# A change to a kernel

A Trainium2 kernel in raw Bass for eight cores. Each change is traced through the code before it is run; then its result is given, and at the end why.

## The reference

~~~python
import jax, jax.numpy as jnp
from jax import lax
import numpy as np
D_MODEL = 1024
BATCH = 8
SEQ = 2048
DEPTH = 1
DEC_BATCH = 128
DEC_SEQ = 8
PAST_LEN = 16384
PAGE_SIZE = 128
D_A = D_MODEL
D_B = D_MODEL
K_A = 3
K_B = 31
PLE_DIM = 256
EPS = 1e-6
LN_EPS = 1e-5
SPLITS = [D_A, 2 * D_A, 3 * D_A, 4 * D_A,
          4 * D_A + D_B, 4 * D_A + 2 * D_B, 4 * D_A + 3 * D_B,
          4 * D_A + 3 * D_B + D_MODEL]
D_IN = 4 * D_A + 3 * D_B + 2 * D_MODEL
kernel_name = "hybrid_shortconv_conformer_conv_decoder_step"
def _rmsnorm(x, g):
    xf = x.astype(jnp.float32)
    y = xf * lax.rsqrt(jnp.mean(xf * xf, axis=-1, keepdims=True) + EPS)
    return (y * g.astype(jnp.float32)).astype(x.dtype)
def _layernorm(x, g, b):
    xf = x.astype(jnp.float32)
    mu = jnp.mean(xf, axis=-1, keepdims=True)
    xc = xf - mu
    var = jnp.mean(xc * xc, axis=-1, keepdims=True)
    y = xc * lax.rsqrt(var + LN_EPS) * g.astype(jnp.float32) + b.astype(jnp.float32)
    return y.astype(x.dtype)
def _causal_dwconv(x_ext, w):
    c = x_ext.shape[-1]
    return lax.conv_general_dilated(
        x_ext, w[:, None, :].astype(x_ext.dtype), window_strides=(1,), padding='VALID',
        dimension_numbers=('NWC', 'WIO', 'NWC'), feature_group_count=c)
def _layer(h, p, buf_a, buf_b, g_mix, w_in, w_conv_a, w_out_a, w_conv_b, b_conv_b,
           ln_g, ln_b, w_out_b, w_o, w_pe, g_ple, w_pg):
    u = _rmsnorm(h, g_mix)
    proj = jnp.einsum('ntd,de->nte', u, w_in)
    a_b, a_c, a_h, a_z, b_v, b_g, b_z, gate_a, gate_b = jnp.split(proj, SPLITS, axis=-1)
    s = a_c * a_h
    ext_a = jnp.concatenate([buf_a.astype(s.dtype), s], axis=1)
    ya = a_b * _causal_dwconv(ext_a, w_conv_a) * jax.nn.silu(a_z)
    ya = jnp.einsum('ntc,cd->ntd', ya, w_out_a)
    new_buf_a = ext_a[:, -(K_A - 1):]
    v = b_v * jax.nn.sigmoid(b_g)
    ext_b = jnp.concatenate([buf_b.astype(v.dtype), v], axis=1)
    c = _causal_dwconv(ext_b, w_conv_b) + b_conv_b
    yb = jax.nn.silu(_layernorm(c, ln_g, ln_b)) * jax.nn.silu(b_z)
    yb = jnp.einsum('ntc,cd->ntd', yb, w_out_b)
    new_buf_b = ext_b[:, -(K_B - 1):]
    m = jax.nn.sigmoid(gate_a) * ya + jax.nn.sigmoid(gate_b) * yb
    h = h + jnp.einsum('ntd,de->nte', m, w_o)
    pe = jnp.einsum('ntp,pd->ntd', p.astype(h.dtype), w_pe)
    pg = jax.nn.sigmoid(jnp.einsum('ntd,de->nte', _rmsnorm(h, g_ple), w_pg))
    h = h + pg * pe
    return h, new_buf_a, new_buf_b
def setup_inputs(seed: int = 0) -> dict:
    key = jax.random.key(seed)
    ks = jax.random.split(key, 24)
    f32 = jnp.float32
    def nrm(k, shape, scale):
        return jax.random.normal(k, shape, f32) * scale
    return {
        "x_prompt": nrm(ks[0], (BATCH, SEQ, D_MODEL), 1.0),
        "x_sample": nrm(ks[1], (DEC_BATCH, DEC_SEQ, D_MODEL), 1.0),
        "state_conv_a": nrm(ks[2], (DEPTH, DEC_BATCH, K_A - 1, D_A), 1.0),
        "state_conv_b": nrm(ks[3], (DEPTH, DEC_BATCH, K_B - 1, D_B), 0.5),
        "p_prompt": nrm(ks[4], (DEPTH, BATCH, SEQ, PLE_DIM), 1.0),
        "p_sample": nrm(ks[5], (DEPTH, DEC_BATCH, DEC_SEQ, PLE_DIM), 1.0),
        "g_mix": 1.0 + nrm(ks[6], (DEPTH, D_MODEL), 0.02),
        "w_in": nrm(ks[7], (DEPTH, D_MODEL, D_IN), D_MODEL ** -0.5),
        "w_conv_a": nrm(ks[8], (DEPTH, K_A, D_A), K_A ** -0.5),
        "w_out_a": nrm(ks[9], (DEPTH, D_A, D_MODEL), D_A ** -0.5),
        "w_conv_b": nrm(ks[10], (DEPTH, K_B, D_B), K_B ** -0.5),
        "b_conv_b": nrm(ks[11], (DEPTH, D_B), 0.02),
        "ln_g": 1.0 + nrm(ks[12], (DEPTH, D_B), 0.02),
        "ln_b": nrm(ks[13], (DEPTH, D_B), 0.02),
        "w_out_b": nrm(ks[14], (DEPTH, D_B, D_MODEL), D_B ** -0.5),
        "w_o": nrm(ks[15], (DEPTH, D_MODEL, D_MODEL), D_MODEL ** -0.5),
        "w_pe": nrm(ks[16], (DEPTH, PLE_DIM, D_MODEL), PLE_DIM ** -0.5),
        "g_ple": 1.0 + nrm(ks[17], (DEPTH, D_MODEL), 0.02),
        "w_pg": nrm(ks[18], (DEPTH, D_MODEL, D_MODEL), D_MODEL ** -0.5),
        "g_final": 1.0 + nrm(ks[19], (D_MODEL,), 0.02),
    }
def reference(x_prompt, x_sample, state_conv_a, state_conv_b, p_prompt, p_sample,
              g_mix, w_in, w_conv_a, w_out_a, w_conv_b, b_conv_b, ln_g, ln_b,
              w_out_b, w_o, w_pe, g_ple, w_pg, g_final):
    n_p = x_prompt.shape[0]
    hp, hs = x_prompt, x_sample
    na_p, nb_p, na_s, nb_s = [], [], [], []
    for i in range(DEPTH):
        lw = (g_mix[i], w_in[i], w_conv_a[i], w_out_a[i], w_conv_b[i], b_conv_b[i],
              ln_g[i], ln_b[i], w_out_b[i], w_o[i], w_pe[i], g_ple[i], w_pg[i])
        za = jnp.zeros((n_p, K_A - 1, D_A), hp.dtype)
        zb = jnp.zeros((n_p, K_B - 1, D_B), hp.dtype)
        hp, ba, bb = _layer(hp, p_prompt[i], za, zb, *lw)
        na_p.append(ba)
        nb_p.append(bb)
        hs, sa, sb = _layer(hs, p_sample[i], state_conv_a[i], state_conv_b[i], *lw)
        na_s.append(sa)
        nb_s.append(sb)
    y_prompt = _rmsnorm(hp, g_final)
    y_sample = _rmsnorm(hs, g_final)
    return (y_prompt, y_sample, jnp.stack(na_p), jnp.stack(nb_p), jnp.stack(na_s), jnp.stack(nb_s))
~~~

## The kernel

This version passes the check below. Parts that the changes do not touch are left out, as marked.

~~~python
import contextlib
import numpy as np
import concourse.bass as bass
import concourse.mybir as mybir
from concourse.bass_utils import run_bass_kernel_spmd
F32 = mybir.dt.float32
BF16 = mybir.dt.bfloat16
AF = mybir.ActivationFunctionType
ALU = mybir.AluOpType
D = 1024
NCH = 8
KB = 31
EPS = 1e-6
LN_EPS = 1e-5
NTOK = 2176
V_GMIX, V_GPLE, V_BCONV, V_LNG, V_LNB = 0, 8, 16, 24, 32
V_WCA = 40
NV = 64
NPH = 8
NBL = 256
NQ = 8
NLAG = 5
NWIN = 336
CHUNKS = [(0, 512), (512, 512), (1024, 512), (1536, 512), (2048, 128)]
class Sched:
# ... lines 26 to 32 left out
    def alias(self, new, old):
        got = set()
        for r in old:
            w = self.last_writer.get(r)
            if w is not None:
                got.add(w)
            got.update(self.readers.get(r, {}).values())
            got |= self.inherit.get(r, set())
        for r in new:
            self.inherit[r] = self.inherit.get(r, set()) | got
    def add(self, eng, fn, reads=(), writes=(), dma=None):
# ... lines 44 to 52 left out
        for r in writes:
            deps |= self.inherit.pop(r, set())
# ... lines 55 to 75 left out
        self.ops.append(dict(eng=eng, chan=chan, fn=fn, deps=keep, dma=dma, seq=seq,
# ... lines 77 to 80 left out
    def emit(self, final_wait_eng="sp"):
# ... lines 82 to 89 left out
        for o in ops:
            if o["signal"] and o["chan"] not in chans:
                chans.append(o["chan"])
        with contextlib.ExitStack() as st:
# ... lines 94 to 126 left out
            def _(e):
                run("pe", e)
            @block.scalar
            def _(e):
                run("act", e)
            @block.vector
            def _(e):
                run("dve", e)
            @block.gpsimd
            def _(e):
                run("pool", e)
            @block.sync
            def _(e):
                run("sp", e)
def build_program():
    nc = bass.Bass("TRN2", target_bir_lowering=False)
    def din(name, shape):
        return nc.dram_tensor(name, shape, F32, kind="ExternalInput").ap()
    def dout(name, shape):
        return nc.dram_tensor(name, shape, F32, kind="ExternalOutput").ap()
    x_d = din("x", [NTOK, D])
    pT_d = din("pT", [128, 2, NTOK])
    sa_d = din("sa", [128, NCH, 32])
    h8_d = din("h8", [NCH, 128, NQ, 80])
    sbh_d = din("sbh", [352, D])
    w_in = din("w_in", [72, 128, D])
    w_oa = din("w_oa", [8, 128, D])
    w_ob = din("w_ob", [8, 128, D])
    w_o = din("w_o", [128, NCH, D])
    w_pg = din("w_pg", [128, NCH, D])
    w_pe = din("w_pe", [128, 2, D])
    tw_d = din("tw", [128, NCH * NQ * NLAG * NPH])
    mask_d = din("mask", [128, 128])
    vecs_d = din("vecs", [128, NV])
    gfin_d = din("gfin", [128, D])
    ident_d = din("ident", [128, 128])
    y_d = dout("y", [NTOK, D])
    ncap_d = dout("nca_p", [128, NCH * 2])
    ncbp_d = dout("ncb_p", [128, NCH * 32])
    ncas_d = dout("nca_s", [128, NCH * 32])
    ncbs_new_d = dout("ncb_s_new", [128, NCH * 128])
# ... lines 168 to 174 stand in the diff
        SIZE = 229344 - BASE
        st.enter_context(nc.sbuf_tensor("arena", [128, SIZE - 64], mybir.dt.uint8))
        size_of = {F32: 4, BF16: 2}
        def at(name, shape, dt, off):
            n = size_of[dt]
            for s in shape[1:]:
                n *= s
            assert off % 32 == 0 and off + n <= SIZE - 64, (name, off, n)
            return nc.alloc_sbuf_tensor_at("t_" + name, shape, dt, offset=BASE + off)
        cur = [0]
        def take(n):
            o = cur[0]
            cur[0] += (n + 31) // 32 * 32
            return o
        def sb(name, shape, dt):
            n = size_of[dt]
            for s in shape[1:]:
                n *= s
            return at(name, shape, dt, take(n))
        o_uT = [take(8 * n * 2) for _, n in CHUNKS]
        uT = [at(f"uT{i}", [128, NCH, n], BF16, o_uT[i]) for i, (_, n) in enumerate(CHUNKS)]
        o_cb = take(NCH * NTOK * 4)
        cb = at("cb", [128, NCH, NTOK], F32, o_cb)
        cbb = cb.bitcast(BF16)
        vecs = sb("vecs", [128, NV], F32)
        idb = sb("idb", [128, 128], BF16)
        onesf = sb("onesf", [128, 128], F32)
        mask = sb("mask", [128, 128], BF16)
        mhalf = sb("mhalf", [128, 1], F32)
        epsc = sb("epsc", [128, 1], F32)
        o_hista = cur[0]
        hista = sb("hista", [128, NCH, 32], F32)
        ssq = sb("ssq", [128, 64], F32)
        msq = sb("msq", [128, 64], F32)
        rsd = sb("rsd", [128, 64], F32)
        vkeep = sb("vkeep", [128, NCH, 32], F32)
        vkeep_s = sb("vkeep_s", [128, NCH, 128], F32)
        skeep = sb("skeep", [128, NCH, 2], F32)
        skeep_s = sb("skeep_s", [128, NCH, 32], F32)
        o_acc = take(2 * NTOK * 4)
        accs = at("accs", [128, NTOK], F32, o_acc)
        accq = at("accq", [128, NTOK], F32, o_acc + NTOK * 4)
        wo_t = at("wo_t", [128, NCH, D], BF16, o_acc)
        NRING = 8
        ring = [sb(f"ring{i}", [128, NCH, 128], BF16) for i in range(NRING)]
        NTMP = 8
        tmp = [sb(f"tmp{i}", [128, 512], F32) for i in range(NTMP)]
# ... lines 222 to 228 stand in the diff
        NC8 = 4
# ... lines 230 to 237 stand in the diff
        sx = sb("sx", [128, 10, NBL], F32)
        sxf = sx.rearrange("p a m -> p (a m)")
        sexts = sb("sexts", [128, 160], F32)
        bzh = sb("bzh", [128, 512], F32)
        SX_RES = [f"sx{si}" for si in range(4)] + ["sxh", "sextsh", "sextsn", "bzh"]
        assert cur[0] <= o_X + 5120 + 4096 + 5440
        o_ya = cur[0]
        yaT = sb("yaT", [128, NCH, NTOK], BF16)
        YA_RES = [f"ya{j}_{si}" for j in range(NCH) for si in range(5)]
        cur[0] = max(cur[0], o_s2end)
        o_r4 = o_cb + 4 * NTOK * 4
        NXS = 6
        xs1 = [at(f"x1{i}", [128, D], F32, o_r4 + 4096 * i) for i in range(NXS)]
        NXB = 4
        xb1 = [at(f"xb1{i}", [128, D], BF16, o_r4 + 4096 * NXS + 2048 * i) for i in range(NXB)]
        X1_RES = [f"x1{i}" for i in range(NXS)] + [f"xb1{i}" for i in range(NXB)]
        wpg_t = at("wpg_t", [128, NCH, D], BF16, o_uT[0])
        A = [at(f"A{i}", [128, D], F32, o) for i, o in enumerate((o_uT[2], o_uT[2] + 4096, o_ya))]
        xb = [at(f"xb{i}", [128, D], BF16, o_uT[3] + 2048 * i) for i in range(2)]
        u2T = [at(f"u2T{i}", [128, NCH, 128], BF16, o_uT[3] + 4096 + 2048 * i) for i in range(2)]
        xs = [at(f"xs{i}", [128, D], F32, o) for i, o in enumerate((o_X, o_X + 4096, o_ya + 4096))]
        wpe_t = at("wpe_t", [128, 2, D], BF16, o_X + 8192)
        B = [at(f"B{i}", [128, D], F32, o_ya + 4096 * (2 + i)) for i in range(2)]
        yt = [at(f"yt{i}", [128, D], F32, o_ya + 4096 * (4 + i)) for i in range(2)]
        gfin = at("gfin", [128, D], F32, o_ya + 4096 * 6)
        pT = [at(f"pT{i}", [128, 2, 128], BF16, o_hista + 512 * i) for i in range(2)]
        ps = st.enter_context(nc.psum_tensor("ps", [128, 8, 512], F32))
        psb = ps.bitcast(BF16)
        S = Sched(nc)
        free_banks = list(range(8))
        def balloc():
            return free_banks.pop(0)
        def bfree(*bs):
            free_banks.extend(bs)
# ... lines 272 to 292 left out
        def sdma(out, in_, reads, writes, key):
            S.add("sp", lambda e: e.dma_start(out=out, in_=in_), reads=reads, writes=writes, dma=key)
        WL, WG = [], []
        def add_group(srcs):
            WG.append(list(range(len(WL), len(WL) + len(srcs))))
            for sap in srcs:
                WL.append((sap, len(WG) - 1))
# ... lines 300 to 308 left out
        for i, job in enumerate(late):
            weave.append(job)
            while n4 * len(late) < (i + 1) * len(s4_jobs) and n4 < len(s4_jobs):
                weave.append(s4_jobs[n4])
                n4 += 1
        seen = set()
        for kind, j, si in weave:
            if (kind, j) not in seen:
                seen.add((kind, j))
                add_group([wcol(2, j), wcol(1, j), wcol(3, j), wcol(0, j)] if kind == "a" else [wcol(6, j)])
# ... lines 319 to 324 left out
        def pump(maxn=8):
            n = 0
            while n < maxn and ring_free and wnext[0] < len(WL):
# ... lines 328 to 330 left out
                k = ring_free.pop(0)
# ... lines 332 to 338 left out
        def wdone(g):
            for t in WG[g]:
                ring_free.append(slot_of[t])
# ... lines 342 to 347 left out
        def proj(b, k_ring, si, o=0, n=None):
# ... lines 349 to 364 left out
        def vcol(off, j):
            return vecs[:, off + j:off + j + 1]
        TILES = [16] + list(range(16))
        def s1_load(i, reads=()):
            t = TILES[i]
            sdma(xs1[i % NXS][:], x_d[128 * t:128 * t + 128, :], reads, [f"x1{i % NXS}"], f"x1{i % NXS}")
# ... lines 371 to 375 left out
        sdma(vecs[:], vecs_d, [], ["vecs"], "vecs")
# ... lines 377 to 394 left out
        def s1_b(i):
# ... lines 396 to 403 left out
            S.add("dve", lambda e: e.tensor_tensor(
                out=uT[si][:, :, o:o + 128], in0=psb[:, b, :].rearrange("p (k t) -> p k t", t=128),
                in1=vecs[:, V_GMIX:V_GMIX + 8].unsqueeze(2).to_broadcast([128, NCH, 128]), op=ALU.mult),
                reads=[f"ps{b}", "vecs"], writes=[f"uT{t}"])
            bfree(b)
        vst_ctr = [0]
        vst_of = {}
        s2w = {}
        def vsd_store(j):
            pdma(vsd[j], vkeep_s[:, j, :], [f"vkeep_s{j}"], [f"vsd{j}"], f"vsd{j % 4}")
        def s2_proj(j, si, o=0, n=None):
            off, full = CHUNKS[si]
            n = n or full
            if j not in s2w:
                s2w[j] = wgroup()
            g, (kg, kv) = s2w[j]
            bg, bv = balloc(), balloc()
            proj(bg, kg, si, o, n)
            proj(bv, kv, si, o, n)
            tg = talloc()
            S.add("act", lambda e: e.activation(out=tmp[tg][:, 0:n], in_=ps[:, bg, 0:n], func=AF.Sigmoid),
                  reads=[f"ps{bg}"], writes=[f"tmp{tg}"])
            if si < 4:
                if o == 0:
                    vst_of[j, si] = vst_ctr[0] % NVST
                    vst_ctr[0] += 1
                q = vst_of[j, si]
                S.add("dve", lambda e: e.tensor_tensor(out=vst[q][:, o:o + n], in0=ps[:, bv, 0:n], in1=tmp[tg][:, 0:n],
                                                       op=ALU.mult),
                      reads=[f"ps{bv}", f"tmp{tg}"], writes=[f"vst{q}"])
                w = min(n, NBL)
                a0, a1 = (off + o + n - 1) // NBL - (n // w - 1), (off + o + n) // NBL
                if a1 > a0:
                    S.add("dve", lambda e: e.tensor_tensor(
                        out=vkeep[:, j, 4 * a0:4 * a1].rearrange("p (a m) -> p a m", m=4),
# ... lines 439 to 445 stand in the diff
                                                       op=ALU.mult),
                      reads=[f"ps{bv}", f"tmp{tg}"], writes=[f"vkeep_s{j}"])
                if j >= 4:
                    vsd_store(j)
            bfree(bg, bv)
# ... lines 451 to 464 stand in the diff
            S.add("dve", lambda e: e.tensor_tensor(
                out=Wp[w].rearrange("p a (c b) -> p a c b", b=NPH),
                in0=mask.rearrange("p (c b) -> p c b", b=NPH).unsqueeze(1).to_broadcast([128, 4 * NLAG, 16, NPH]),
                in1=tw[:, c0:c0 + 4 * NLAG, :].unsqueeze(2).to_broadcast([128, 4 * NLAG, 16, NPH]), op=ALU.mult),
                reads=["tw", "mask"], writes=[f"Wp{w}"])
        c8_ctr = [0]
        def conv_half(j, hh):
            s, w = j % 2, (2 * j + hh) % NWP
            for pr in range(2):
                b0, b1 = balloc2()
                for u, b in enumerate((b0, b1)):
                    qq = 2 * pr + u
                    q = 4 * hh + qq
                    for d in range(NLAG):
# ... lines 479 to 485 stand in the diff
                S.add("act", lambda e, b0=b0, b1=b1, x=x: e.activation(out=c8[x][:], in_=two(b0, b1, 0, NBL),
                                                                       func=AF.Copy),
                      reads=[f"ps{b0}", f"ps{b1}"], writes=[f"c8{x}"])
                S.add("act", lambda e, b0=b0, b1=b1, q0=q0: e.activation(out=c8s[s][:, q0:q0 + 2, :],
# ... lines 490 to 497 stand in the diff
        def w_next(k):
# ... lines 499 to 534 stand in the diff
                for b, a, nm in ((b1, accs, "accs"), (b2, accq, "accq")):
                    S.add("pe", lambda e, b=b, a=a, off=off, n=n: e.matmul(
                        ps[:, b, 0:n], lhsT=onesf[:], rhs=a[:, off:off + n], start=True, stop=True),
                        reads=["onesf", f"{nm}{si}"], writes=[f"ps{b}"])
                S.add("dve", lambda e, b1=b1, off=off, n=n: e.tensor_scalar(
                    out=accs[:, off:off + n], in0=ps[:, b1, 0:n], scalar1=1.0 / D, scalar2=None, op0=ALU.mult),
                    reads=[f"ps{b1}"], writes=[f"accs{si}"])
                tv = talloc()
                S.add("dve", lambda e, off=off, n=n, tv=tv: e.tensor_tensor(
                    out=tmp[tv][:, 0:n], in0=accs[:, off:off + n], in1=accs[:, off:off + n], op=ALU.mult),
                    reads=[f"accs{si}"], writes=[f"tmp{tv}"])
                S.add("dve", lambda e, b2=b2, off=off, n=n, tv=tv: e.scalar_tensor_tensor(
                    out=accq[:, off:off + n], in0=ps[:, b2, 0:n], scalar=1.0 / D, in1=tmp[tv][:, 0:n],
                    op0=ALU.mult, op1=ALU.subtract),
                    reads=[f"ps{b2}", f"tmp{tv}"], writes=[f"accq{si}"])
                bfree(b1, b2)
            for si, (off, n) in enumerate(CHUNKS):
                S.add("act", lambda e, off=off, n=n: e.activation(
                    out=accq[:, off:off + n], in_=accq[:, off:off + n], func=AF.Ln, bias=epsc[:, 0:1]),
                    reads=[f"accq{si}", "epsc"], writes=[f"accq{si}"])
                S.add("act", lambda e, off=off, n=n: e.activation(
                    out=accq[:, off:off + n], in_=accq[:, off:off + n], func=AF.Exp, scale=-0.5),
                    reads=[f"accq{si}"], writes=[f"accq{si}"])
            for si, (off, n) in enumerate(CHUNKS):
                S.add("dve", lambda e, off=off, n=n: e.scalar_tensor_tensor(
                    out=accs[:, off:off + n], in0=accs[:, off:off + n], scalar=-1.0, in1=accq[:, off:off + n],
                    op0=ALU.mult, op1=ALU.mult),
                    reads=[f"accs{si}", f"accq{si}"], writes=[f"accs{si}"])
        def taps(j, si, tz_ap, tz_res):
            off, n = CHUNKS[si]
            if si < 4:
                tp = [sxf[:, off + NBL * k:off + NBL * k + n] for k in range(3)]
                rr = ["sxh", "sx0"] if si == 0 else [f"sx{si - 1}", f"sx{si}"]
            else:
                tp = [sexts[:, 16 * k:16 * k + 128] for k in range(3)]
                rr = ["sextsh", "sextsn"]
            t2 = talloc()
            S.add("dve", lambda e: e.tensor_scalar(
                out=tmp[t2][:, 0:n], in0=tp[0], scalar1=vecs[:, V_WCA + 3 * j:V_WCA + 3 * j + 1], scalar2=None,
                op0=ALU.mult), reads=rr + ["vecs"], writes=[f"tmp{t2}"])
            for k in (1, 2):
                S.add("dve", lambda e, k=k: e.scalar_tensor_tensor(
                    out=tmp[t2][:, 0:n], in0=tp[k], scalar=vecs[:, V_WCA + 3 * j + k:V_WCA + 3 * j + k + 1],
                    in1=tmp[t2][:, 0:n], op0=ALU.mult, op1=ALU.add),
                    reads=rr + ["vecs", f"tmp{t2}"], writes=[f"tmp{t2}"])
            S.add("dve", lambda e: e.tensor_tensor(out=yaT[:, j, off:off + n], in0=tmp[t2][:, 0:n], in1=tz_ap,
                                                   op=ALU.mult),
                  reads=[f"tmp{t2}", tz_res], writes=[f"ya{j}_{si}"])
        s3w = {}
        def s3_job(j, si):
# ... lines 585 to 588 left out
            bh, bc, bz, bb = [balloc() for _ in range(4)]
# ... lines 590 to 595 left out
                  reads=[f"ps{bh}"], writes=[f"tmp{th}"])
            if si < 4:
                sdst, sres = sxf[:, 512 + off:512 + off + n], f"sx{si}"
            else:
                S.add("pool", lambda e: e.tensor_copy(out=sexts[:, 0:32], in_=hista[:, j, :]),
                      reads=["hista"], writes=["sextsh"])
                sdst, sres = sexts[:, 32:160], "sextsn"
            S.add("dve", lambda e: e.tensor_tensor(out=sdst, in0=ps[:, bc, 0:n], in1=tmp[th][:, 0:n], op=ALU.mult),
                  reads=[f"ps{bc}", f"tmp{th}"], writes=[sres])
            if si == 3:
                S.add("pool", lambda e: e.tensor_copy(out=sx[:, 0:2, 1:NBL], in_=sx[:, 8:10, 0:NBL - 1]),
                      reads=["sx3"], writes=["sxh"])
                S.add("pool", lambda e: e.tensor_copy(out=skeep[:, j, :].unsqueeze(2), in_=sx[:, 8:10, NBL - 1:NBL]),
                      reads=["sx3"], writes=[f"skeep{j}"])
            if si == 4:
                S.add("pool", lambda e: e.tensor_copy(out=skeep_s[:, j, :], in_=sexts[:, 128:160]),
                      reads=["sextsn"], writes=[f"skeep_s{j}"])
            tz = talloc()
            S.add("act", lambda e: e.activation(out=tmp[tz][:, 0:n], in_=ps[:, bz, 0:n], func=AF.Silu),
                  reads=[f"ps{bz}"], writes=[f"tmp{tz}"])
            if si == 3:
                zap, zres = bzh[:, 0:n], "bzh"
            else:
                zap, zres = tmp[tz][:, 0:n], f"tmp{tz}"
            S.add("dve", lambda e: e.tensor_tensor(out=zap, in0=ps[:, bb, 0:n], in1=tmp[tz][:, 0:n], op=ALU.mult),
                  reads=[f"ps{bb}", f"tmp{tz}"], writes=[zres])
            bfree(bh, bc, bz, bb)
            if si != 3:
                taps(j, si, zap, zres)
            if si == 2:
                taps(j, 3, bzh[:], "bzh")
        s4w, s4x = {}, {}
        def s4_pre(j, si):
            off, n = CHUNKS[si]
            tx = talloc()
# ... lines 631 to 637 stand in the diff
            S.add("act", lambda e: e.activation(
                out=tmp[tx][:, 0:n], in_=tmp[tx][:, 0:n], func=AF.Silu, scale=vcol(V_LNG, j), bias=vcol(V_LNB, j)),
                reads=[f"tmp{tx}", "vecs"], writes=[f"tmp{tx}"])
            s4x[j, si] = tx
        def s4_job(j, si):
            off, n = CHUNKS[si]
            if j not in s4w:
                s4w[j] = wgroup()
            g, (kz,) = s4w[j]
            pz = balloc()
            proj(pz, kz, si)
            if si == 4:
                wdone(g)
            tx, tb = s4x[j, si], talloc()
            S.add("act", lambda e: e.activation(out=tmp[tb][:, 0:n], in_=ps[:, pz, 0:n], func=AF.Silu),
# ... lines 653 to 659 stand in the diff
            off, n = CHUNKS[si]
            if j not in s5w:
                s5w[j] = wgroup()
            g, (kga, kgb, ka, kbb) = s5w[j]
            pga, pgb, pya, pyb = [balloc() for _ in range(4)]
            proj(pga, kga, si)
            proj(pgb, kgb, si)
            mm8(pya, ka, lambda k: yaT[:, k, off:off + n], lambda k: [f"ya{k}_{si}"], n)
            mm8(pyb, kbb, lambda k: cbb[:, k, 2 * off:2 * off + n], lambda k: [f"yb{k}_{si}"], n)
            if si == 4:
                wdone(g)
            ta, tb = talloc(), talloc()
            for p, t in ((pga, ta), (pgb, tb)):
                S.add("act", lambda e, p=p, t=t: e.activation(out=tmp[t][:, 0:n], in_=ps[:, p, 0:n], func=AF.Sigmoid),
                      reads=[f"ps{p}"], writes=[f"tmp{t}"])
            for p, t in ((pya, ta), (pyb, tb)):
                S.add("dve", lambda e, p=p, t=t: e.tensor_tensor(out=tmp[t][:, 0:n], in0=ps[:, p, 0:n],
                                                                 in1=tmp[t][:, 0:n], op=ALU.mult),
# ... lines 678 to 684 stand in the diff
            q = t % 3
            sdma(xs[q][:], x_d[128 * t:128 * t + 128, :], [], [f"xs{q}"], f"xs{q}")
        def s6_p(t):
            pdma(pT[t % 2][:], pT_d[:, :, 128 * t:128 * t + 128], [], [f"pT{t % 2}"], f"pT{t % 2}")
        def s6_A(t):
            si = 4 if t == 16 else t // 4
            o, n = CHUNKS[si]
            mcol = 2 * o + n + 128 * t - o
            q, x = t % 3, t % 2
            b0, b1 = balloc2()
            for h, b in enumerate((b0, b1)):
                for k in range(NCH):
                    S.add("pe", lambda e, h=h, b=b, k=k: e.matmul(
                        ps[:, b, :], lhsT=cbb[:, k, mcol:mcol + 128], rhs=wo_t[:, k, 512 * h:512 * h + 512],
                        start=(k == 0), stop=(k == NCH - 1)),
                        reads=[f"m{k}_{si}", f"wo{k // 4}"], writes=[f"ps{b}"])
            S.add("dve", lambda e: e.tensor_tensor(
                out=A[q].rearrange("p (h d) -> p h d", h=2), in0=two(b0, b1, 0, 512),
                in1=xs[q].rearrange("p (h d) -> p h d", h=2), op=ALU.add),
                reads=[f"ps{b0}", f"ps{b1}", f"xs{q}"], writes=[f"A{q}"])
            bfree(b0, b1)
            S.add("act", lambda e: e.activation(out=xb[x][:], in_=A[q][:], func=AF.Copy),
                  reads=[f"A{q}"], writes=[f"xb{x}"])
            s6[t] = rms_stats(A[q][:], [f"A{q}"], xs[q][:], [f"xs{q}"])
        def s6_B(t):
            x = t % 2
            b = balloc()
            for k in range(NCH):
                S.add("pe", lambda e, k=k: e.transpose(out=psb[:, b, k * 128:(k + 1) * 128],
                                                       in_=xb[x][:, k * 128:(k + 1) * 128], identity=idb[:]),
                      reads=[f"xb{x}", "idb"], writes=[f"ps{b}"])
            S.add("dve", lambda e: e.tensor_tensor(
                out=u2T[x][:], in0=psb[:, b, :].rearrange("p (k t) -> p k t", t=128),
                in1=vecs[:, V_GPLE:V_GPLE + 8].unsqueeze(2).to_broadcast([128, NCH, 128]), op=ALU.mult),
                reads=[f"ps{b}", "vecs"], writes=[f"u2T{x}"])
# ... lines 720 to 752 left out
        def s6_out(t):
            x = t % 2
            rs_ap, rs_res = s6["y", t]
            S.add("dve", lambda e: e.scalar_tensor_tensor(out=yt[x][:], in0=B[x][:], scalar=rs_ap, in1=gfin[:],
                                                          op0=ALU.mult, op1=ALU.mult),
                  reads=[f"B{x}", rs_res, "gfin"], writes=[f"yt{x}"])
            sdma(y_d[128 * t:128 * t + 128, :], yt[x][:], [f"yt{x}"], [], f"yt{x}")
        s1_a1(0)
        s1_a2(0)
        pump(2)
        s1_load(3, ["ring3"])
        s1_load(4, ["ring5"])
        s1_load(5, ["ring5"])
        s1_b(0)
        nxt = [1]
        s1_a1(1)
        def s1_step():
            i = nxt[0]
            if i < len(TILES):
                nxt[0] += 1
                s1_b(i)
                s1_a2(i + 1)
                s1_a1(i + 2)
        def piece(j, i):
            if i == 0:
                s2_proj(j, 4)
            else:
                s2_proj(j, 0, 128 * (i - 1), 128)
        FIRST = [(0, 0), (s1_b, 1), (1, 0), (0, 1), (1, 1), (s1_a1, 2), (2, 0), (s1_a2, 2), (2, 1), (s1_b, 2),
                 (s1_a1, 3), (0, 2), (1, 2), (s1_a2, 3), (2, 2), (s1_b, 3), (s1_a1, 4), (3, 0), (3, 1), (s1_a2, 4),
                 (s1_a1, 5), (3, 2)]
        s1_a2(1)
        for f, i in FIRST:
            if f in (0, 1, 2, 3):
                piece(f, i)
            else:
# ... lines 789 to 807 stand in the diff
                S.add("pool", lambda e: e.memset(epsc[:], LN_EPS), writes=["epsc"])
                for i in range(2):
                    S.add("pool", lambda e, i=i: e.memset(v8[i][:, :, 0:4], 0.0), writes=[f"v8{i}z"])
            if p == 2:
                for j in range(4):
                    vsd_store(j)
# ... lines 814 to 822 stand in the diff
            k = hk[0]
            j, h = halves[k]
            hk[0] += 1
            conv_half(j, h)
            if h == 0 and j >= 1:
                conv_back(j - 1)
            if h == 1 and j + 2 < NCH:
                pend.append(j + 2)
        def half_end(k):
# ... lines 832 to 861 stand in the diff
        s3_job(0, 3)
        conv_samples(7)
        for _ in range(2):
            half()
            half_end(hk[0] - 1)
        S.alias([f"ya{j}_{si}" for j in range(5) for si in range(5)], MID)
        S.alias([f"ya{j}_{si}" for j in range(5, 8) for si in range(5)], LATE)
# ... lines 869 to 874 stand in the diff
        s3_job(1, 3)
        acc(7)
        s3_job(1, 0)
        s3_job(1, 1)
        ln_stats()
        s3_job(1, 2)
        s3_job(1, 4)
        sdma(ncbp_d, vkeep.rearrange("p a b -> p (a b)"), [f"vkeep{j}" for j in range(NCH)], [], "o_ncbp")
        sdma(ncbs_new_d, vkeep_s.rearrange("p a b -> p (a b)"), [f"vkeep_s{j}" for j in range(NCH)], ["vkdone"], "o_ncbs")
        todo = weave[10:]
        for i, (kind, j, si) in enumerate(todo):
            if kind == "a":
                s3_job(j, si)
                if i + 1 < len(todo) and todo[i + 1][0] == "b":
                    s4_pre(*todo[i + 1][1:])
            else:
                s4_job(j, si)
                if i + 1 < len(todo) and todo[i + 1][0] == "b":
                    s4_pre(*todo[i + 1][1:])
        sdma(ncap_d, skeep.rearrange("p a b -> p (a b)"), [f"skeep{j}" for j in range(NCH)], [], "o_ncap")
        sdma(ncas_d, skeep_s.rearrange("p a b -> p (a b)"), [f"skeep_s{j}" for j in range(NCH)], [], "o_ncas")
        sdma(ncbs_hist_d, sbh_d, [], [], "o_hist")
        ACC = [f"acc{c}{si}" for c in "sq" for si in range(5)]
        S.alias(["wo0", "wo1"], ACC)
        S.alias(["wpe", "xs0", "xs1"], SX_RES)
        S.alias(["pT0", "pT1"], ["hista"])
        for j in range(NCH - 1):
            for si in range(5):
                s5_job(j, si)
            if j in (0, 1):
                pdma(wo_t[:, 4 * j:4 * j + 4, :], w_o[:, 4 * j:4 * j + 4, :], [], [f"wo{j}"], f"wo{j}")
            if j == 2:
                pdma(wpe_t[:], w_pe, [], ["wpe"], "wpe")
            if j == 5:
# ... lines 909 to 915 left out
        S.alias(["wpg0", "wpg1"], [f"uT{t}" for t in range(8)])
# ... lines 917 to 919 left out
        S.alias(["A0", "A1"], [f"uT{t}" for t in range(8, 12)])
        s5_job(j, 3)
        S.alias(["xb0", "xb1", "u2T0", "u2T1"], [f"uT{t}" for t in range(12, 16)])
        s6_A(0)
        s5_job(j, 4)
        S.alias(["A2", "xs2", "B0", "B1", "yt0", "yt1", "gfin"], YA_RES)
        sdma(gfin[:], gfin_d, [], ["gfin"], "gfin")
# ... lines 927 to 945 left out
def kernel(x_prompt, x_sample, state_conv_a, state_conv_b, p_prompt, p_sample,
# ... lines 947 to 952 left out
    vecs = np.zeros((128, NV), np.float32)
    vecs[:, V_GMIX:V_GMIX + 8] = fm(g_mix[0])
    vecs[:, V_GPLE:V_GPLE + 8] = fm(g_ple[0])
    vecs[:, V_BCONV:V_BCONV + 8] = fm(b_conv_b[0])
    vecs[:, V_LNG:V_LNG + 8] = fm(ln_g[0])
    vecs[:, V_LNB:V_LNB + 8] = fm(ln_b[0])
    vecs[:, V_WCA:V_WCA + 24] = f(w_conv_a[0]).reshape(3, 8, 128).transpose(2, 1, 0).reshape(128, 24)
    bylag = np.zeros((D, 7 + 40), np.float32)
    bylag[:, 7:7 + KB] = f(w_conv_b[0])[::-1].T
    tw = np.zeros((NCH * NQ, 16, NPH, NLAG * NPH), np.float32)
    for a in range(NPH):
        tw[:, :, a, :] = bylag[:, 7 - a:47 - a].reshape(NCH * NQ, 16, NLAG * NPH)
    tw = f(tw.reshape(NCH * NQ, 128, NLAG * NPH).transpose(1, 0, 2).reshape(128, -1))
# ... lines 966 to 971 left out
    def rows(w):
        return f(f(w).reshape(-1, 128, D).transpose(1, 0, 2))
    shared = dict(w_in=cols(w_in[0]), w_oa=cols(w_out_a[0]), w_ob=cols(w_out_b[0]), w_o=rows(w_o[0]),
                  w_pg=rows(w_pg[0]), w_pe=rows(w_pe[0]), tw=tw, mask=mask, vecs=vecs, gfin=gfin, ident=ident)
    def phases(a):
        return f(a).reshape(NBL, NPH, -1).transpose(1, 0, 2).reshape(NPH * NBL, -1)
# ... lines 978 to 981 left out
    for c in range(NC):
# ... lines 983 to 992 left out
        h8 = hist.reshape(16, 5, NPH, NCH, NQ, 16).transpose(3, 5, 2, 4, 0, 1)
        m["h8"] = f(h8.reshape(NCH, 128, NQ, 80))
        m["sbh"] = f(sbuf[s0:s0 + 16, 8:30].transpose(1, 0, 2).reshape(352, D))
        in_maps.append(m)
# ... lines 997 to 1000 left out
    def unphase(y):
        return y.reshape(NPH, NBL, D).transpose(1, 0, 2).reshape(NPH * NBL, D)
# ... lines 1003 to 1016 left out
~~~

## The check

Each version is built for the chip and then run in the instruction-level simulator with its race detector on. The run must end, and the outputs must be finite and agree with the reference within bounds. A version can fail by a data race, a semaphore race, a deadlock, NaN or inf, wrong values, a read of memory that it has not written, or a refusal by the build. The simulator fills memory that was never written with NaN and refuses most reads of bytes that still belong to an earlier tile.

## Change 1, to the kernel above

~~~diff
--- before.py
+++ after.py
@@ -168,7 +168,6 @@
     ncbs_hist_d = dout("ncb_s_hist", [352, D])
     vd = [nc.dram_tensor(f"vd{j}", [128, 2048], BF16, kind="Internal").ap() for j in range(NCH)]
     vsd = [nc.dram_tensor(f"vsd{j}", [128, 128], BF16, kind="Internal").ap() for j in range(NCH)]
-    cd = [nc.dram_tensor(f"cd{j}", [128, 2048], F32, kind="Internal").ap() for j in range(NCH)]
     csd = [nc.dram_tensor(f"csd{j}", [128, 128], F32, kind="Internal").ap() for j in range(NCH)]
     with contextlib.ExitStack() as st:
         BASE = 16512
@@ -222,7 +221,8 @@
         o_X = cur[0]
         tw = sb("tw", [128, NCH * NQ * NLAG, NPH], BF16)
         NVST = 4
-        vst = [sb(f"vst{i}", [128, 512], BF16) for i in range(NVST)]
+        vrow = sb("vrow", [128, NVST * 512], BF16)
+        vst = [vrow[:, 512 * i:512 * i + 512] for i in range(NVST)]
         v8 = [sb(f"v8{i}", [128, NQ, 340], BF16) for i in range(2)]
         NWP = 3
         Wp = [sb(f"Wp{i}", [128, 4 * NLAG, 128], BF16) for i in range(NWP)]
@@ -230,8 +230,8 @@
         c8 = [sb(f"c8{i}", [128, 2, NBL], F32) for i in range(NC8)]
         c8s = [sb(f"c8s{i}", [128, NQ, 16], F32) for i in range(2)]
         vs8 = [sb(f"vs8{i}", [128, NQ, 16], BF16) for i in range(2)]
-        EARLY = ["tw"] + [f"vst{i}" for i in range(NVST)] + [f"v80{c}" for c in "zph"]
-        MID = EARLY + [f"v81{c}" for c in "zph"] + [f"Wp{i}" for i in range(NWP)]
+        EARLY = ["tw"] + [f"vst{i}" for i in range(NVST)] + [f"v80{c}" for c in "zph"] + [f"v80p{q}" for q in range(NQ)]
+        MID = EARLY + [f"v81{c}" for c in "zph"] + [f"v81p{q}" for q in range(NQ)] + [f"Wp{i}" for i in range(NWP)]
         LATE = MID + [f"c8{i}" for i in range(NC8)] + [f"c8s{i}" for i in range(2)] + [f"vs8{i}" for i in range(2)]
         o_s2end = cur[0]
         cur[0] = o_X
@@ -439,7 +439,7 @@
                         in0=ps[:, bv, 0:n].rearrange("p (a m) -> p a m", m=w)[:, :, w - 4:w],
                         in1=tmp[tg][:, 0:n].rearrange("p (a m) -> p a m", m=w)[:, :, w - 4:w], op=ALU.mult),
                         reads=[f"ps{bv}", f"tmp{tg}"], writes=[f"vkeep{j}"])
-                if o + n == full:
+                if o + n == full and j < 7:
                     sdma(vd[j][:, off:off + full], vst[q][:], [f"vst{q}"], [f"vd{j}_{si}"], f"vst{q}")
             else:
                 S.add("dve", lambda e: e.tensor_tensor(out=vkeep_s[:, j, :], in0=ps[:, bv, 0:n], in1=tmp[tg][:, 0:n],
@@ -451,14 +451,23 @@
         def conv_load(j):
             s = j % 2
             pdma(v8[s][:, :, 260:340], h8_d[j], [], [f"v8{s}h"], f"v8{s}h")
-            sdma(v8[s][:, :, 4:260], vd[j].rearrange("c (a m) -> (c a) m", m=NBL).rearrange("(q r) m -> r q m", r=128),
-                 [f"vd{j}_{si}" for si in range(4)], [f"v8{s}p"], f"v8{s}p")
+            if j < 7:
+                sdma(v8[s][:, :, 4:260], vd[j].rearrange("c (a m) -> (c a) m", m=NBL).rearrange("(q r) m -> r q m", r=128),
+                     [f"vd{j}_{si}" for si in range(4)], [f"v8{s}p"], f"v8{s}p")
+            else:
+                for q in range(NQ):
+                    sdma(v8[s][:, q, 4:260], vrow[16 * q:16 * q + 16, :].rearrange("c (a m) -> c a m", m=NBL),
+                         [f"vst{i}" for i in range(NVST)], [f"v8{s}p"] if q == 0 else [f"v8{s}p{q}"], f"v8{s}p{q}")
+        def vs_load(j):
+            s = j % 2
             sdma(vs8[s][:], vsd[j].rearrange("c (a m) -> (c a) m", m=16).rearrange("(q r) m -> r q m", r=128),
                  [f"vsd{j}"], [f"vs8{s}"], f"vs8{s}")
         def conv_samples(j):
             s = j % 2
             S.add("dve", lambda e: e.tensor_copy(out=v8[s][:, :, 264:340:5], in_=vs8[s][:]),
                   reads=[f"vs8{s}"], writes=[f"v8{s}h"])
+            if j + 2 < NCH:
+                vs_load(j + 2)
         def w_build(j, hh):
             w = (2 * j + hh) % NWP
             c0 = (j * NQ + 4 * hh) * NLAG
@@ -479,7 +488,7 @@
                         S.add("pe", lambda e, b=b, qq=qq, q=q, d=d: e.matmul(
                             ps[:, b, 0:NWIN], lhsT=Wp[w][:, qq * NLAG + d, :], rhs=v8[s][:, q, 4 - d:4 - d + NWIN],
                             start=(d == 0), stop=(d == NLAG - 1)),
-                            reads=[f"Wp{w}", f"v8{s}z", f"v8{s}p", f"v8{s}h"], writes=[f"ps{b}"])
+                            reads=[f"Wp{w}", f"v8{s}z", f"v8{s}p", f"v8{s}p{q}", f"v8{s}h"], writes=[f"ps{b}"])
                 x = c8_ctr[0] % NC8
                 c8_ctr[0] += 1
                 q0 = 4 * hh + 2 * pr
@@ -490,8 +499,10 @@
                                                                          in_=two(b0, b1, 260, NWIN, 5), func=AF.Copy),
                       reads=[f"ps{b0}", f"ps{b1}"], writes=[f"c8s{s}"])
                 bfree(b0, b1)
-                rows = cd[j].rearrange("c (b m) -> (c b) m", m=NBL).rearrange("(q r) m -> r q m", r=128)
-                sdma(rows[:, q0:q0 + 2, :], c8[x][:], [f"c8{x}"], [f"cd{j}_{q0}"], f"c8{x}")
+                for u in range(2):
+                    p0 = 16 * (q0 + u)
+                    sdma(cb[p0:p0 + 16, j, 0:2048].rearrange("c (b m) -> c b m", m=NBL), c8[x][:, u, :],
+                         [f"c8{x}"], [f"cq{j}_{q0 + u}"], f"c8{x}{u}")
             if hh == 1:
                 sdma(csd[j].rearrange("c (b m) -> (c b) m", m=16).rearrange("(q r) m -> r q m", r=128), c8s[s][:],
                      [f"c8s{s}"], [f"csd{j}"], f"c8s{s}")
@@ -499,36 +510,38 @@
             if NWP <= k < 2 * NCH:
                 w_build(k // 2, k % 2)
         def conv_back(j):
-            if j == 4:
-                S.alias([f"c{q}_{si}" for q in range(4, 8) for si in range(5)], X1_RES)
-            sdma(cb[:, j, 0:2048], cd[j], [f"cd{j}_{q}" for q in (0, 2, 4, 6)], [f"c{j}_{si}" for si in range(4)],
-                 f"cb{j % 2}")
             sdma(cb[:, j, 2048:NTOK], csd[j], [f"csd{j}"], [f"c{j}_4"], f"cbs{j % 2}")
-        def acc(j):
+        def crow(j, si):
+            return [f"c{j}_4"] if si == 4 else [f"cq{j}_{q}" for q in range(NQ)]
+        def acc_s(j):
             for a, b, sis in ((0, 1024, (0, 1)), (1024, NTOK, (2, 3, 4))):
                 if j == 0:
                     S.add("dve", lambda e, a=a, b=b: e.tensor_scalar(
                         out=accs[:, a:b], in0=cb[:, j, a:b], scalar1=vcol(V_BCONV, j), scalar2=None, op0=ALU.add),
-                        reads=[f"c{j}_{si}" for si in sis] + ["vecs"], writes=[f"accs{si}" for si in sis])
+                        reads=sum((crow(j, si) for si in sis), ["vecs"]), writes=[f"accs{si}" for si in sis])
                 else:
                     S.add("dve", lambda e, a=a, b=b: e.scalar_tensor_tensor(
                         out=accs[:, a:b], in0=cb[:, j, a:b], scalar=vcol(V_BCONV, j), in1=accs[:, a:b],
                         op0=ALU.add, op1=ALU.add),
-                        reads=[f"c{j}_{si}" for si in sis] + [f"accs{si}" for si in sis] + ["vecs"],
+                        reads=sum((crow(j, si) for si in sis), ["vecs"]) + [f"accs{si}" for si in sis],
                         writes=[f"accs{si}" for si in sis])
+        def acc_q(j):
             for si, (off, n) in enumerate(CHUNKS):
                 if j == 0:
                     S.add("act", lambda e, off=off, n=n: e.activation(
                         out=accq[:, off:off + n], in_=cb[:, j, off:off + n], func=AF.Square, bias=vcol(V_BCONV, j)),
-                        reads=[f"c{j}_{si}", "vecs"], writes=[f"accq{si}"])
+                        reads=crow(j, si) + ["vecs"], writes=[f"accq{si}"])
                     continue
                 tq = talloc()
                 S.add("act", lambda e, off=off, n=n, tq=tq: e.activation(
                     out=tmp[tq][:, 0:n], in_=cb[:, j, off:off + n], func=AF.Square, bias=vcol(V_BCONV, j)),
-                    reads=[f"c{j}_{si}", "vecs"], writes=[f"tmp{tq}"])
+                    reads=crow(j, si) + ["vecs"], writes=[f"tmp{tq}"])
                 S.add("dve", lambda e, off=off, n=n, tq=tq: e.tensor_tensor(
                     out=accq[:, off:off + n], in0=accq[:, off:off + n], in1=tmp[tq][:, 0:n], op=ALU.add),
                     reads=[f"tmp{tq}", f"accq{si}"], writes=[f"accq{si}"])
+        def acc(j):
+            acc_s(j)
+            acc_q(j)
         def ln_stats():
             for si, (off, n) in enumerate(CHUNKS):
                 b1, b2 = balloc(), balloc()
@@ -631,7 +644,7 @@
             S.add("dve", lambda e: e.scalar_tensor_tensor(
                 out=tmp[tx][:, 0:n], in0=cb[:, j, off:off + n], scalar=vcol(V_BCONV, j), in1=accq[:, off:off + n],
                 op0=ALU.add, op1=ALU.mult),
-                reads=[f"c{j}_{si}", f"accq{si}", "vecs"], writes=[f"tmp{tx}"])
+                reads=crow(j, si) + [f"cr{j}_{si}", f"accq{si}", "vecs"], writes=[f"tmp{tx}"])
             S.add("dve", lambda e: e.tensor_tensor(
                 out=tmp[tx][:, 0:n], in0=tmp[tx][:, 0:n], in1=accs[:, off:off + n], op=ALU.add),
                 reads=[f"tmp{tx}", f"accs{si}"], writes=[f"tmp{tx}"])
@@ -653,7 +666,7 @@
                   reads=[f"ps{pz}"], writes=[f"tmp{tb}"])
             S.add("dve", lambda e: e.tensor_tensor(
                 out=cbb[:, j, 2 * off:2 * off + n], in0=tmp[tx][:, 0:n], in1=tmp[tb][:, 0:n], op=ALU.mult),
-                reads=[f"tmp{tx}", f"tmp{tb}"], writes=[f"yb{j}_{si}", f"c{j}_{si}"])
+                reads=[f"tmp{tx}", f"tmp{tb}"], writes=[f"yb{j}_{si}", f"cr{j}_{si}"])
             bfree(pz)
         s5w = {}
         def s5_job(j, si):
@@ -678,7 +691,7 @@
                       reads=[f"ps{p}", f"tmp{t}"], writes=[f"tmp{t}"])
             S.add("dve", lambda e: e.tensor_tensor(
                 out=cbb[:, j, 2 * off + n:2 * off + 2 * n], in0=tmp[ta][:, 0:n], in1=tmp[tb][:, 0:n], op=ALU.add),
-                reads=[f"tmp{ta}", f"tmp{tb}", f"c{j}_{si}"], writes=[f"m{j}_{si}"])
+                reads=[f"tmp{ta}", f"tmp{tb}", f"cr{j}_{si}"], writes=[f"m{j}_{si}"])
             bfree(pga, pgb, pya, pyb)
         s6 = {}
         def s6_x(t):
@@ -789,19 +802,20 @@
                 f(i)
         nxt[0] = 4
         PIECES = [(0, 256, 128, (0, 1, 0, 0)), (0, 384, 128, (1, 0, 1, 0))]
-        PIECES += [(1, 0, 256, (1, 0, 1, 0)), (1, 256, 256, (1, 1, 1, 1))]
-        PIECES += [(2, 0, 512, (1, 1, 1, 1)), (3, 0, 512, (0, 0, 0, 0))]
+        PIECES += [(c, o, 256, (1, 0, 1, 0)) for c in (1, 2, 3) for o in (0, 256)]
         builds = [(0, 0), (0, 1), (1, 0)]
         for p, (si, o, n, prep) in enumerate(PIECES):
             for j in range(4):
                 s2_proj(j, si, o, n)
-                if si == 3:
+                if si == 3 and o + n == 512:
                     wdone(s2w[j][0])
                 if prep[j]:
                     s1_step()
-                if si == 2 and builds:
+                if si == 3 and o == 0 and builds:
                     w_build(*builds.pop(0))
-                if si == 3 and 1 <= j < 3:
+                if si == 2 and o == 0 and j < 2:
+                    vs_load(j)
+                if si == 3 and o > 0 and 1 <= j < 3:
                     conv_load(j - 1)
             if p == 0:
                 S.add("pool", lambda e: e.memset(onesf[:], 1.0), writes=["onesf"])
@@ -814,9 +828,10 @@
                 pdma(mask[:], mask_d, [], ["mask"], "mask")
                 pdma(tw.rearrange("p a b -> p (a b)"), tw_d, [], ["tw"], "tw")
                 sdma(hista[:], sa_d, [], ["hista"], "hista")
+        S.alias([f"cq{q}_{g}" for q in range(4, 8) for g in range(NQ)] + [f"c{q}_4" for q in range(4, 8)], X1_RES)
         jobs = [(j, si) for j in range(4, 8) for si in (4, 0, 1, 2, 3)]
         halves = [(j, h) for j in range(NCH) for h in range(2)]
-        POS = [2, 3, 4, 6, 7, 8, 10, 11, 13, 14]
+        POS = [2, 3, 4, 5, 6, 7, 8, 9, 11, 13, 16, 18]
         hk = [0]
         pend = []
         def half():
@@ -832,30 +847,30 @@
             w_next(k + NWP)
             j, h = halves[k]
             if h == 1 and j >= 2:
-                acc(j - 2)
+                acc_s(j - 2)
+            if h == 0 and j >= 3:
+                acc_q(j - 3)
         owed = []
         for i, (j, si) in enumerate(jobs):
-            for c in range(5):
-                if POS[2 * c] == i:
+            for c in range(6):
+                if POS[2 * c] - (c > 0) == i:
                     conv_samples(c)
             s2_proj(j, si)
             if si == 3:
                 wdone(s2w[j][0])
             while owed:
                 half_end(owed.pop(0))
-            while hk[0] < 10 and POS[hk[0]] == i:
+            while hk[0] < 12 and POS[hk[0]] == i:
                 owed.append(hk[0])
                 half()
             while pend and (pend[0] < j or (pend[0] == j and si == 3)):
                 conv_load(pend.pop(0))
             if i == len(jobs) - 3:
-                conv_samples(5)
-        for _ in range(4):
-            if hk[0] == 11:
                 conv_samples(6)
+        while owed:
+            half_end(owed.pop(0))
+        for _ in range(2):
             half()
-            while pend:
-                conv_load(pend.pop(0))
             half_end(hk[0] - 1)
         S.alias(SX_RES, EARLY)
         S.add("pool", lambda e: e.memset(sx[:, 0:2, 0:1], 0.0), writes=["sxh"])
@@ -869,6 +884,7 @@
         s3_job(0, 0)
         conv_back(7)
         s3_job(0, 1)
+        acc_q(5)
         acc(6)
         s3_job(0, 2)
         s3_job(0, 4)
~~~

### Trace

1. Hunks in order.
 - DRAM `cd` is dropped.
 - `vst` becomes four 512-column slices of one `vrow` [128, 2048].
 - `EARLY`/`MID` gain the names `v80p{q}`, `v81p{q}`.
 - The `vd` store is limited to j < 7.
 - `conv_load(7)` reads `vrow` in eight SBUF-to-SBUF DMAs.
 - The `vs8` load leaves `conv_load` and becomes `vs_load`, called from the pieces loop and from `conv_samples`.
 - The conv matmul also reads `v8{s}p{q}`.
 - `c8` goes straight to `cb` partitions 16q..16q+15, under the names `cq{j}_{q}`.
 - `conv_back` keeps only the sample part. `acc` splits into `acc_s` and `acc_q`.
 - `cr{j}_{si}` replaces `c{j}_{si}` in stages 4 and 5.
 - `PIECES`, `prep`, `POS` and the half loops change. The `X1_RES` alias moves before the jobs.

2. Are slots and columns right for `vrow` at j = 7? In the first phase each chunk takes four slots, so `vst_ctr` is 16 when j = 4 begins. For j = 7, si = 0..3 get counts 28..31, which are slots 0..3. `vrow[:, 512*si]` therefore holds chunk si. `"c (a m) -> c a m"` with m=256 gives [16, 8, 256], element order 8c+a, the same row order that `vd` gave. Dim 0 alone steps partitions and later dims stay within the row, which is what the Trainium skill requires of an SBUF-side DMA pattern.

3. Does the `c8` to `cb` copy keep the mapping? Partition r of `c8[x][:, u, :]` is channel r//8, phase r%8 of group q0+u. The destination is `cb[16q:16q+16, j, 0:2048]` as [16, 8, 256], again in order 8c+b. Both sides hold 32768 elements. The mapping agrees with the removed trip through `cd`.

4. Are there hazards on `v8[1]` with per-q names? Conv matmuls of j = 5 now read `v81p` and `v81p{q}`. The q=0 load of j = 7 writes `v81p`, after all those readers. Load q≥1 writes `v81p{q}`, after the matmuls of that q. The j = 7 matmul lists both names, so it waits on both. Closed by `reads=[f"Wp{w}", f"v8{s}z", f"v8{s}p", f"v8{s}p{q}", f"v8{s}h"]`.

5. Is stage 1 finished before the moved alias? `nxt` is 4, so i = 4..16 needs 13 steps. The new `prep` gives 1 + 2 + 6·2 = 15. Piece (2,0) needs tiles 8 and 9, that is i = 9 and 10, and these ran during (1,256). Piece (3,256) needs i = 15 and 16, which ran during (3,0). All stage 1 accesses are recorded before `S.alias([f"cq{q}_{g}"...], X1_RES)`.

6. Jobs by index: i 0-4 are j=4, i 5-9 are j=5, i 10-14 are j=6, i 15-19 are j=7, each with si in the order 4, 0, 1, 2, 3. Halves run at `POS = [2, 3, 4, 5, 6, 7, 8, 9, 11, 13, 16, 18]`. The `conv_load`s fall at i=3 (2), 5 (3), 7 (4), 9 (5, with si==3), 14 (6) and 19 (7, after `s2_proj(7, 3)`). Every half k follows its load: half 4 at 6, half 6 at 8, half 8 at 11, half 10 at 16. These are fine.

7. Does `conv_samples(c)` follow the history load of c? It runs at `POS[2 * c] - (c > 0)`: i = 2, 3, 5, 7, 10, 15. The loads of 2, 3, 4 and 5 came at 3, 5, 7 and 9, all earlier. `conv_samples(6)` at 17 follows load 6 at 14. That order holds.

8. Who writes `vsd{j}` before each `vs_load(j)`? For 0 and 1 the loads come at piece index 4, after the stores at `p == 2`. `conv_samples(0)` at i=2 loads 2 and `conv_samples(1)` at i=3 loads 3, both stored. `conv_samples(2)` at i=5 loads 4, stored at i=0. `conv_samples(3)` at i=7 loads 5, stored at i=5.

9. `conv_samples(4)` runs at i = 11 - 1 = 10 and calls `vs_load(6)`. In the loop body `conv_samples(c)` stands before `s2_proj(j, si)`. `jobs[10]` is (6, 4), and `vsd_store(6)` is called only inside that `s2_proj`, by `if j >= 4: vsd_store(j)`. So the load of `vsd[6]` is added before its only store. The same occurs for c = 5: i = 16 - 1 = 15, `vs_load(7)`, while `jobs[15]` is (7, 4).

10. Could the scheduler still put the store first? A read dependency comes from the last writer already recorded, and none exists for `vsd6` at that moment. The load is then a reader of `vsd6`. The later store writes `vsd6` and picks up that reader as a dependency, so it waits behind the load. The order is therefore fixed the wrong way round rather than racing. Before the change this load sat in `conv_load(6)`, issued after chunk (6,3), hence after the store.

11. What does the load bring? `vsd` is `kind="Internal"` and nothing else writes it, so all of `vsd[6]` is unwritten. `vs8[0]` takes those bytes. `conv_samples(6)` copies them into `v8[0][:, :, 264:340:5]`, and matmuls of j = 6 read them at `4 - d : 4 - d + NWIN`. They reach `c8s`, `csd[6]`, `cb[:, 6, 2048:]` and the layernorm sums `accs4`/`accq4`, hence every sample token in `y`. No later `vs_load(6)` repairs this.

12. Remaining places. `acc_q(0..4)` falls at h == 0 ends of j = 3..7; `acc_q(5)` is explicit, then `acc(6)` and `acc(7)`: all eight are covered. `crow` for si<4 lists all eight `cq` names. `cr{j}_{si}` orders the stage 4 read of `cb` before its rewrite. `c8{x}0` and `c8{x}1` are both readers of `c8{x}`, so reuse waits on both.

13. Weighing: layouts, slot order and aliases hold. The certain fault is the read of never-written DRAM `vsd6` (then `vsd7`), fixed by program order on every schedule. It is met at the load, or at the first engine read of the NaN fill. It would otherwise appear as NaN in the outputs. The forecast is a read of unwritten memory, with NaN as the nearest alternative label.

Verdict before the run: it reads memory that it has not written, or goes out of bounds (chance of passing: 4 in 100).

### Result

The version produced NaN or inf.

~~~text
NonfiniteError: vsd6 has 16384 nan elements, 100%
~~~

## Trying a fix

Step 9 found it: at i = 10, `conv_samples(4)` calls `vs_load(6)` before `s2_proj(6, 4)` stores `vsd6`. All 128 × 128 = 16384 elements are therefore NaN. `vsd7` has the same slip at i = 15. Placing `conv_samples` after `s2_proj` cures both.

~~~diff
--- before.py
+++ after.py
@@ -853,8 +853,8 @@
         owed = []
         for i, (j, si) in enumerate(jobs):
+            s2_proj(j, si)
             for c in range(6):
                 if POS[2 * c] - (c > 0) == i:
                     conv_samples(c)
-            s2_proj(j, si)
             if si == 3:
                 wdone(s2w[j][0])
~~~

`vsd_store(6)` and `vsd_store(7)` are now recorded at i = 10 and 15 before their loads, so each load depends on its store. Every `conv_samples(c)` still precedes half 2c, even c = 0 at i = 2, and follows its history load. No buffer, bank or semaphore is added. The main risk is a second fault, in the new `vrow` and `cb` copies, that the NaN hid. Chance of passing: 88 in 100.

The patched version passed the check.

The run confirms that both stores now precede their loads, and it brought no second fault to light; the patched version was not run on a chip. The patch cures the fault and keeps every part of the change. It also changes the queue order in the other iterations: the `conv_samples` copy now stands on `dve`, and the next `vs_load` on `sp`, behind that iteration's projection work. Dropping `- (c > 0)` would also place the loads after the stores, at i = 11 and i = 16; no run tried that.

## Why change 1 failed

The rule comes from the dependency code: a read waits for the last writer already recorded, so a load added before its store has nothing to wait for, on any schedule. Before the change the load stood in `conv_load(j)`, called after the last chunk of j, and therefore after the store. A chip would be harmed too (not run): the load would fetch stale DRAM contents, and the sample outputs would be wrong.

The trace in hindsight. The forecast was right about the cause, though step 13 put an unwritten read first and named NaN only as the "nearest alternative label"; the message reports NaN. Step 9 decided it, by comparing the index of each load with that of its store and, since the two share an iteration, the order of the calls in the loop body, and its count holds. Step 10, on how a recorded reader holds back a later store, rests in part on the left-out body of `add`. The pass of the patched version, in which both loads follow their stores, bears out step 9, and supports steps 2 to 7 and 12 as far as the simulator checks. The message bears out the start of step 11, that all of `vsd6` was unwritten; the path from there to `y` is read from the code, since the message stops at `vsd6`.

To carry over. When a read of any buffer, or the write that it needs, moves to another point of a hand-ordered schedule, compute the loop index of every such read and write, the last trips included, and where the two share an iteration check which call comes first.
